# A change to a kernel

A Trainium2 kernel in raw Bass. Each change is traced through the code before it is run; then its result is given, and at the end why.

## The inputs

From the reference program:

~~~python
D_MODEL = 1024
BATCH = 1
SEQ = 2048
DEPTH = 1
D_MIX = D_MODEL
D_REC = D_MIX // 2
D_ATT = D_MIX - D_REC
N_LRU_BLOCKS = 8
LRU_BLOCK = D_REC // N_LRU_BLOCKS
LRU_C = 8.0
CONV_WIDTH = 4
HEAD_DIM = 64
N_HEADS = D_ATT // HEAD_DIM
DILATED_PATTERNS = ((128, 1), (512, 4), (2048, 16))
ROPE_THETA = 10000.0
NORM_EPS = 1e-6
NEG_INF = -1e30
D_IN_PROJ = 2 * D_REC + 4 * D_ATT
SPLIT_IDX = (D_REC, 2 * D_REC, 2 * D_REC + D_ATT, 2 * D_REC + 2 * D_ATT, 2 * D_REC + 3 * D_ATT)
DEPTH_2 = 2
GRID_W = 64
CTX_LEN = 256
BRANCH = 256
MIX_WIDTH = 4 * BRANCH
CONV_K = 3
ATT_HEADS = 4
ATT_KV_HEADS = 2
Q_BLOCK = 128
HG_HEADS = 4
HG_DK = BRANCH // HG_HEADS
HG_DV = BRANCH // HG_HEADS
HG_CHUNK = 64
FN_GROUPS = 4
FN_DIM = BRANCH // FN_GROUPS
EPS = 1e-6
IN_SPLITS = (256, 256, 256, 256,
             256, 128, 128, 256,
             256, 256, 256, 256, 256,
             256, 256)
IN_COLS = 3584
_drawn_inputs = setup_inputs
def setup_inputs(seed=0):
    out = dict(first_inputs(seed))
    for name, value in second_inputs(seed + 1).items():
        if name != "x":
            out[name + "_2"] = value
    return out
def setup_inputs(seed=0):
    import zlib
    import numpy as np
    out = dict(_drawn_inputs(seed))
    spreads = {}
    factors = {'conv_b': 3.954,
     'b_rg_a': 30.417,
     'b_rg_x': 8.0,
     'ctx_2': 8.0,
     'c_ctx_2': 8.0,
     'b_mod_2': 2.754,
     'q_norm_g_2': 8.0,
     'k_norm_g_2': 8.0,
     'hgrn_lb_2': 6.21,
     'hgrn_norm_g_2': 4.027}
    for name, (base, spread) in spreads.items():
        noise = np.random.default_rng([zlib.crc32(name.encode()), seed]).standard_normal(out[name].shape)
        drawn = base * np.exp(spread * noise) if base else spread * noise
        out[name] = __import__('jax').numpy.asarray(drawn.astype(out[name].dtype))
    for name, factor in factors.items():
        out[name] = (out[name] * factor).astype(out[name].dtype)
    return out
~~~

## The kernel

This version passes the check below. Parts that the changes do not touch are left out, as marked.

~~~python
from contextlib import ExitStack, contextmanager
import numpy as np
import concourse.bass as bass
from concourse import mybir
F32 = mybir.dt.float32
F32R = mybir.dt.float32r
I32 = mybir.dt.int32
ALU = mybir.AluOpType
ACT = mybir.ActivationFunctionType
AXX = mybir.AxisListType.X
P = 128
D = 1024
S = 2048
KT = D // P
NT = S // P
CH = 512
GC = 256
EPS = 1e-6
# ... lines 19 to 29 left out
    def at(self, n):
        return self.base + n
class Env:
    def __init__(self, nc, A):
        self.nc, self.A = nc, A
# ... lines 35 to 41 left out
    def sem(self, name):
        if name not in self.sems:
            if self.free:
                self.sems[name] = self.free.pop()
            else:
                self.made += 1
                self.sems[name] = Sem(self.stack.enter_context(self.nc.semaphore(f"{name}_{self.made}")))
        return self.sems[name]
# ... lines 50 to 52 left out
    def stage(self):
        before = set(self.sems)
        yield
        self.retire(*sorted(n for n in self.sems if n not in before and n not in LASTING))
    def sb(self, ctx, name, shape, dt=F32):
        self.n_names += 1
        return ctx.enter_context(self.nc.sbuf_tensor(f"{name}_{self.n_names}", shape, dt))
    def sb_over(self, name, shape, dt, offset):
        self.n_names += 1
        return self.nc.alloc_sbuf_tensor_at(f"{name}_{self.n_names}", shape, dt, offset=offset)
    def banks(self, ctx, name, n):
        self.n_names += 1
        return [ctx.enter_context(self.nc.psum_tensor(f"{name}{i}_{self.n_names}", [P, CH], F32)) for i in range(n)]
    def load_groups(self, eng, upto):
        for g in range(self.loaded, min(upto, len(self.groups))):
            if g >= 2:
                eng.wait_ge(self.sem("w_used").h, g - 1)
            ap, c0 = self.groups[g]
            eng.dma_start(self.wring[:, g % 2, :, :],
                          ap[:, c0:c0 + GC].rearrange("(k p) c -> p k c", p=P)).then_inc(self.sem(f"w_loaded{g % 2}").h, 16)
        self.loaded = max(self.loaded, min(upto, len(self.groups)))
# ... lines 74 to 78 left out
        self.eng, self.sem, self.n = eng, sem, 0
# ... lines 80 to 86 left out
    nc, A = env.nc, env.A
# ... lines 88 to 95 left out
    place, tile, at = {}, 0, 0
    for name, _, n in rows:
# ... lines 98 to 102 left out
    env.place = place
# ... lines 104 to 107 left out
    ld, tr, ev = env.sem("vec_loaded"), env.sem("vec_turned"), env.sem("vec_copied")
# ... lines 109 to 126 left out
        pt = env.banks(ctx, "ps_cols", 1)[0]
        ps2 = pm[3]
        block = ctx.enter_context(nc.Block())
# ... lines 130 to 160 left out
            def turn(g):
                pe.wait_ge(rc.h, 2 * g + 2)
                for m in range(4):
                    mm = pe.transpose(pt[:, 4 * g + m:4 * g + m + 1], row[0:1, g, m * P:(m + 1) * P], env.ident[0:1, 0:1])
                mm.then_inc(tn.h, 1)
# ... lines 166 to 282 left out
def stage_norm(env, hT, pieces, rows=None):
    nc = env.nc
    tiles, groups = [], []
    for src, n, col0, mod in pieces:
# ... lines 287 to 292 left out
    sq, ms, rs, xn, tb = env.sem("x_squared"), env.sem("x_mean"), env.sem("x_rstd"), env.sem("x_normed"), env.sem("x_turned")
    ev = [env.sem("turn_copied_act"), env.sem("turn_copied_dve")]
# ... lines 295 to 298 left out
        junk = env.sb(ctx, "x_junk", [P, 2, D])
        st = env.sb(ctx, "x_stat", [P, 3, len(tiles)])
        ps = [env.banks(ctx, "ps_turn_a", 2), env.banks(ctx, "ps_turn_d", 2)]
        block = ctx.enter_context(nc.Block())
        @block.sync
        def _(sp):
            for i, (src, t) in enumerate(tiles):
                if i < RX and rows is not None:
                    continue
                if i >= RX:
                    sp.wait_ge(tb.h, tb.at(8 * group_of[i - RX] + 8))
                sp.dma_start(x[:, i % RX, :], src[t * P:(t + 1) * P, :]).then_inc(xl[i % RX].h, 16)
            env.load_groups(sp, env.next_group + 2)
# ... lines 312 to 329 left out
        def _(pool):
            for i in range(len(tiles)):
                pool.wait_ge(ms.h, ms.at(i + 1))
                pool.tensor_tensor(st[:, 2, i:i + 1], st[:, 1, i:i + 1], env.mhalf[:, :], ALU.pow).then_inc(rs.h, 1)
# ... lines 334 to 342 left out
            def mean(i):
                dve.wait_ge(sq.h, sq.at(i + 1))
                dve.tensor_scalar(st[:, 1, i:i + 1], st[:, 0, i:i + 1], 1.0 / D, EPS, ALU.mult, ALU.add).then_inc(ms.h, 1)
# ... lines 346 to 358 left out
        def _(pe):
            for gi, (g0, m, col, mod) in enumerate(groups):
                pe.wait_ge(xn.h, xn.at(g0 + m))
                for k in range(KT):
                    n = 4 * gi + k // 2
                    if n >= 2:
                        pe.wait_ge(ev[k % 2].h, ev[k % 2].at(n - 1))
                    for j in range(m):
                        mm = pe.transpose(ps[k % 2][n % 2][:, j * P:(j + 1) * P],
                                          x[:, (g0 + j) % RX, k * P:(k + 1) * P], env.ident[:, :])
                    mm.then_inc(tb.h, 1)
# ... lines 370 to 372 left out
    for s_, c_ in ((sq, n), (ms, n), (rs, n), (xn, n), (tb, 8 * g), (ev[0], 4 * g), (ev[1], 4 * g)):
        s_.base += c_
def stage_recurrent(env, hT, yaT, sumsq, ya_d):
    nc, A = env.nc, env.A
# ... lines 377 to 396 left out
        block = ctx.enter_context(nc.Block())
# ... lines 398 to 498 left out
        def _(pool):
            pool.memset(wg[:, :, :, :], 0.0).then_inc(env.sem("wg_zero").h, 1)
            for c in range(CT):
                pool.wait_ge(sg.h, sg.at((2 * c + 2) * NCH))
                pool.wait_ge(cv.h, cv.at(c + 1))
                pool.tensor_tensor(ii[:, :], ii[:, :], xc[:, :], ALU.mult).then_inc(ix.h, 1)
# ... lines 505 to 539 left out
    for s_, c_ in ((xe, CT * NCH), (ge, CT * NCH), (pm_x, CT * NCH), (pm_g, CT * NCH), (cv, CT), (gm, 2 * CT * NCH),
                   (sg, 2 * CT * NCH), (ab, 2 * CT), (sd, CT), (rt, CT), (ix, CT), (yd, CT), (y2, CT), (ss, CT)):
# ... lines 542 to 551 left out
    fhs, fls, whs, wls, stp = (env.sem(n) for n in ("features_high", "features_low", "weights_high", "weights_low", "step_mm"))
    av, rd, st = env.sem("plain_out"), env.sem("rope_read"), env.sem("rope_sum")
# ... lines 554 to 564 left out
        wl = [env.sb_over("weights_low", [P, KT, CH], F32R, at + B16) for at in w_at]
# ... lines 566 to 569 left out
        pt = env.banks(ctx, "ps_qk", 4)
        block = ctx.enter_context(nc.Block())
        tiles = lambda x: [ps[2 * (x % 2) + i] for i in range(2)]
        @block.sync
        def _(sp):
            for x in range(2 * NC):
                j, q = divmod(x, NC)
                if q == 0:
                    env.load_groups(sp, g0 + 2 * j + 4)
                sp.wait_ge(av.h, av.at(2 * x + 2))
                rows = (v_d, gb_d)[j].rearrange("(t p) c -> p t c", p=P)
                sp.dma_start(rows[:, 2 * q:2 * q + 2, :], vb[j][:, x % NRO, :, :]).then_inc(dv[x % NRO].h, 16)
            env.load_groups(sp, g0 + 8)
            for i in range(NRO):
                sp.wait_ge(dv[i].h, dv[i].at(16 * (2 * NC // NRO)))
        @block.tensor
        def _(pe):
            def turn(y):
                pe.wait_ge(st.h, st.at(2 * (y + 1)))
                for h in range(2):
                    n = 2 * y + h
                    if n >= 4:
                        pe.wait_ge(tc.h, tc.at(n - 3))
                    for pr in range(2):
                        for i in range(2):
                            c = (2 * h + pr) * P
                            mm = pe.transpose(pt[n % 4][:, (2 * pr + i) * P:(2 * pr + i + 1) * P],
                                              a_[:, (2 * y + i) % NRN, c:c + P], env.ident[:, :])
                    mm.then_inc(tq.h, 1)
# ... lines 599 to 733 left out
        def _(pool):
            for r in range(4 * NC):
                pool.wait_ge(rd.h, rd.at(r + 1))
                pool.tensor_tensor(a_[:, r % NRN, :], a_[:, r % NRN, :], b_[:, r % 2, :], ALU.add).then_inc(st.h, 1)
    for s_, c_ in ((fhs, NS), (fls, NS), (whs, 16), (wls, 16), (stp, NS), (av, 4 * NC), (rd, 4 * NC), (st, 4 * NC), (tq, 4 * NC),
                   (tc, 4 * NC), (yst, 16 * CT)):
# ... lines 740 to 743 left out
def stage_dilated(env, vspace, QT, KTt, v_d, res_d, mod_d, yaT, ya_d):
# ... lines 745 to 766 left out
    ms = [env.sem("mod2_stored0"), env.sem("mod2_stored1")]
    yld = env.sem("ya_loaded")
    with ExitStack() as ctx:
        V = vspace[:, :, :].rearrange("p (b x) s -> p b (x s)", b=2).rearrange("p b (t c) -> p b t c", c=H1 * HD)
# ... lines 771 to 780 left out
        pt = env.banks(ctx, "ps_pt", 2)
        pv = env.banks(ctx, "ps_pv", 2)
        block = ctx.enter_context(nc.Block())
# ... lines 784 to 845 left out
            def turn(u):
                w = plan[u][5]
                pe.wait_ge(ex.h, ex.at(4 * (u + 1)))
                for b in range(2):
                    if u >= 1:
                        c = (tc0, tc1)[b]
                        pe.wait_ge(c.h, c.at(u))
                    for j in range(2):
                        for x in range(w):
                            mm = pe.transpose(pt[b][:, (j * w + x) * P:(j * w + x + 1) * P],
                                              pr[:, u % 2, 2 * b + j, x * P:(x + 1) * P], env.ident[:, :])
                    mm.then_inc(tm.h, 1)
# ... lines 858 to 966 left out
    for s_, c_ in (*((ml[i], 16 * len(range(i, MH, NM))) for i in range(NM)), (mu, MH), (mk, U), (cw, 1), (yld, 16 * CT), (ms[0], 16 * MH), (ms[1], 16 * MH),
                   (smm, U), (sm_, 4 * U), (ex, 4 * U), (tm, 2 * U), (tc0, U), (tc1, U), (pvm, U), (pvc, U),
                   (vl[0], 32), (vl[1], 16), (rs[0], 16 * (U // 4)), (rs[1], 16 * (U // 4))):
        s_.base += c_
def stage_output1(env, yaT, sumsq, res_d, gb_d, gate, h_d, gate_d, mod_d):
    nc, A = env.nc, env.A
# ... lines 973 to 978 left out
    wl = [env.sem(f"wo_loaded{i}") for i in range(4)]
    whs, wls, rai, ra = env.sem("wo_high"), env.sem("wo_low"), env.sem("ra_mean"), env.sem("ra_ready")
    mn, wx, rm, ad, yb = (env.sem(n) for n in ("min_ready", "weight_exp", "rows_weighted", "rows_added", "yb_done"))
    yah, yal, tm, tch, tcl = (env.sem(n) for n in ("ya_high", "ya_low", "yb_turned", "yb_high", "yb_low"))
    sqy, iny, pwy, sqm, inm, pwm = (env.sem(n) for n in ("yb_sq", "yb_mean", "yb_rstd", "mix_sq", "mix_mean", "mix_rstd"))
    mma, mmb, pa, pb, st = (env.sem(n) for n in ("out_a", "out_b", "out_a_scaled", "out_b_added", "out_sum"))
# ... lines 985 to 987 left out
        whi = env.sb(ctx, "w_out_high", [P, KT, D], F32R)
        wlo = env.sb(ctx, "w_out_low", [P, KT, D], F32R)
# ... lines 990 to 995 left out
        junk = env.sb(ctx, "junk", [P, o + D])
# ... lines 997 to 1011 left out
        block = ctx.enter_context(nc.Block())
# ... lines 1013 to 1076 left out
            def turn(t):
                pe.wait_ge(yb.h, yb.at(t + 1))
                if t >= 1:
                    pe.wait_ge(tcl.h, tcl.at(t))
                for j in range(4):
                    mm = pe.transpose(pT[:, j * P:(j + 1) * P], ybn[:, t % 2, j * P:(j + 1) * P], env.ident[:, :])
                mm.then_inc(tm.h, 1)
# ... lines 1084 to 1243 left out
    for s_, c_ in (*((x, 32) for x in wl), (whs, KT), (wls, KT), (rai, 1), (ra, 1), (mn, NT), (wx, NT), (rm, NT), (ad, 2 * NT),
                   (yb, NT), (yah, NT), (yal, NT), (tm, NT), (tch, NT), (tcl, NT), (sqy, NT), (iny, NT), (pwy, NT), (sqm, NT),
                   (inm, NT), (pwm, NT), (mma, NT), (mmb, NT), (pa, 2 * NT), (pb, 2 * NT), (st, NT), (mu, 1), (md, 32), (gcs, 2),
                   (gtn, 1), (gdn, 64), *((hs[i], 16 * len(range(i, NT, NX))) for i in range(NX)),
                   *((ld[i], 64 * len(range(i, NT, NB))) for i in range(NB)),
                   *((xld[i], 16 * len(range(i, NT, NB))) for i in range(NB))):
        s_.base += c_
CTX = 256
W = S + CTX
# ... lines 1253 to 1257 left out
        self.env, self.hT, self.jobs, self.g0 = env, hT, jobs, env.next_group
# ... lines 1259 to 1262 left out
        self.wl = env.sb(ctx, "weights_low", [P, KT, GC], F32R)
        self.ps = env.banks(ctx, "ps_proj", 8)
        names = ("features_high", "features_low", "weights_high", "weights_low", "step_mm")
        self.fhs, self.fls, self.whs, self.wls, self.stp = (env.sem(n) for n in names)
# ... lines 1267 to 1277 left out
        env, KS, NB = self.env, self.KS, self.NB
# ... lines 1279 to 1301 left out
        env, KS, NB = self.env, self.KS, self.NB
# ... lines 1303 to 1328 left out
        env, KS, NB = self.env, self.KS, self.NB
# ... lines 1330 to 1362 left out
        for s_, c_ in ((self.fhs, n), (self.fls, n), (self.whs, 2 * g), (self.wls, 2 * g), (self.stp, n)):
            s_.base += c_
        for e, s_ in self.out.items():
# ... lines 1366 to 1371 left out
        block = ctx.enter_context(nc.Block())
# ... lines 1373 to 1381 left out
        def _(sp):
            env.load_groups(sp, proj.g0 + 3 + 1)
        @block.tensor
        def _(pe):
            proj.tensor(pe)
        @block.scalar
        def _(act):
            proj.scalar(act, take)
        @block.vector
        def _(dve):
            proj.vector(dve, None)
# ... lines 1393 to 1395 left out
def stage_hgrn_scan(env, layer, d, hT, qT, vN, oT, out_ctx):
    nc, A = env.nc, env.A
# ... lines 1398 to 1402 left out
    PH, SKEW, RS = 11, 5, 8
# ... lines 1404 to 1409 left out
    with ExitStack() as ctx:
# ... lines 1411 to 1416 left out
        st = env.sb(ctx, "state", [P, 2, RS, HD])
# ... lines 1418 to 1423 left out
        block = ctx.enter_context(nc.Block())
# ... lines 1425 to 1434 left out
        def _(sp):
            env.load_groups(sp, g + 1 + 1)
# ... lines 1437 to 1471 left out
            def turn(s, pr):
                n = steps[s][1]
                pe.wait_ge(up[pr].h, up[pr].at(ups(s + 1)))
                if s + 1 < NSTEP:
                    pe.wait_ge(sg[pr].h, sg[pr].at(2 * s + 4))
                for i in range(n):
                    mm = pe.transpose(pf[pr][:, i * P:(i + 1) * P], kb[:, s % 2, pr, i * P:(i + 1) * P], env.ident[:, :])
                mm.then_inc(tm[pr].h, 1)
# ... lines 1480 to 1595 left out
        def _(dve):
# ... lines 1597 to 1613 left out
            def keep(s, pr, ph):
# ... lines 1615 to 1618 left out
                for h in range(2):
# ... lines 1620 to 1622 left out
                    ins = dve.copy_predicated(dst, mask, src)
                ins.then_inc(cp[pr].h, 1)
            for pr, s, ph in slots():
                col, n = steps[s]
# ... lines 1627 to 1669 left out
        for s_, c_ in ((pj, NSTEP), (sg, 2 * NSTEP), (fl, 2 * NSTEP if layer == 1 else 0), (pd, 7 * NSTEP), (sc, 8 * (NSTEP - off)),
                       (up, ups(NSTEP)), (cp, 6 * (NSTEP - off)), (ca, 2 * (NSTEP - off)), (tm, NSTEP), (tc, NSTEP),
                       (um, NSTEP), (su, WT), (om, NSTEP - off), (oc, NSTEP - off), (qs, NSTEP - off)):
# ... lines 1673 to 1675 left out
def stage_hgrn_norm(env, layer, oT, zT, chunks):
    nc = env.nc
    units = [(pr, c) for pr in range(2) for c in chunks]
    sq, mm_, rt, rc, sd, yo = (env.sem(n) for n in ("o_squared", "o_mean", "o_root", "o_recip", "o_scaled", "o_gated"))
    with ExitStack() as ctx:
# ... lines 1681 to 1683 left out
        block = ctx.enter_context(nc.Block())
        gains = env.cols("hgrn_norm_g_2", 4)
        @block.scalar
        def _(act):
            for u in range(len(units) + 1):
                if u < len(units):
# ... lines 1690 to 1692 left out
                    act.activation(o2[:, u % 2, 0:n], oT[:, pr, c0:c0 + n], ACT.Square).then_inc(sq.h, 1)
                if u >= 1:
# ... lines 1695 to 1699 left out
                    act.activation(rr[:, v % 2, 0:n], ps[v % 2][:, 0:n], ACT.Sqrt, bias=env.eps[:, :]).then_inc(rt.h, 1)
        @block.tensor
        def _(pe):
            for u, (pr, (c0, n)) in enumerate(units):
                pe.wait_ge(sq.h, sq.at(u + 1))
                if u >= 2:
                    pe.wait_ge(rt.h, rt.at(u - 1))
                pe.matmul(ps[u % 2][:, 0:n], env.headmean[:, :], o2[:, u % 2, 0:n], start=True, stop=True).then_inc(mm_.h, 1)
        @block.vector
        def _(dve):
            for u, (pr, (c0, n)) in enumerate(units):
                o = oT[:, pr, c0:c0 + n]
                dve.wait_ge(rt.h, rt.at(u + 1))
                dve.reciprocal(rr[:, u % 2, 0:n], rr[:, u % 2, 0:n]).then_inc(rc.h, 1)
                dve.wait_ge(rc.h, rc.at(u + 1))
                dve.scalar_tensor_tensor(out=o, in0=o, scalar=gains[:, 2 * layer + pr:2 * layer + pr + 1],
                                         in1=rr[:, u % 2, 0:n], op0=ALU.mult, op1=ALU.mult).then_inc(sd.h, 1)
        @block.gpsimd
        def _(pool):
            for u, (pr, (c0, n)) in enumerate(units):
                o = oT[:, pr, c0:c0 + n]
                pool.wait_ge(sd.h, sd.at(u + 1))
                pool.tensor_tensor(o, o, zT[:, pr, c0:c0 + n], ALU.mult).then_inc(yo.h, 1)
    for s_ in (sq, mm_, rt, rc, sd, yo):
        s_.base += len(units)
def stage_qkv2(env, layer, hT, q_d, room, spare, KA, KB, VN, qtiles):
    nc, A = env.nc, env.A
# ... lines 1727 to 1729 left out
    NQ, NK = 3, 4
    mmd, nrm, rp, st = env.sem("proj_mm"), env.sem("qk_normed"), env.sem("rope_read"), env.sem("rope_sum")
    sq, mn, pw, vv = env.sem("qk_sq"), env.sem("qk_mean"), env.sem("qk_rstd"), env.sem("v_kept")
    tq, kh, kl = env.sem("k_turned"), env.sem("k_high"), env.sem("k_low")
    qs = [env.sem(f"q_stored{i}") for i in range(NQ)]
    with ExitStack() as ctx:
# ... lines 1736 to 1739 left out
        take, at = {}, 0
# ... lines 1741 to 1744 left out
        nn, ta, tb, qn, nat = ring("nn", 2), ring("ta", 2), ring("tb", 2), ring("qn", NQ), ring("nat", NK)
        cs = spare[:, 0:64 * NT].rearrange("p (i t e) -> p i t e", i=2, t=NT)
        ps = env.banks(ctx, "ps_proj", 4)
        pt = env.banks(ctx, "ps_k", NK)
        block = ctx.enter_context(nc.Block())
        ld = env.sem("axial_loaded")
        @block.sync
        def _(sp):
            sp.dma_start(cs[:, :, :, :], A["k_axial"]).then_inc(ld.h, 16)
            sp.dma_start(gn[:, 0, :], A["q_norm_g_2"][layer:layer + 1, :].to_broadcast([P, HD])).then_inc(ld.h, 16)
            sp.dma_start(gn[:, 1, :], A["k_norm_g_2"][layer:layer + 1, :].to_broadcast([P, HD])).then_inc(ld.h, 16)
            env.load_groups(sp, g0 + 2)
            for t in range(qtiles):
                sp.wait_ge(st.h, st.at(t + 1))
                sp.dma_start(q_d[t * P:(t + 1) * P, :], qn[:, t % NQ, :]).then_inc(qs[t % NQ].h, 16)
            env.load_groups(sp, g0 + 2 + 1)
            for i in range(NQ):
                sp.wait_ge(qs[i].h, qs[i].at(16 * len(range(i, qtiles, NQ))))
        @block.tensor
        def _(pe):
            def turn(u):
                g, t, nh = units[u]
                if g == 0:
                    return
                pe.wait_ge(st.h, st.at(u + 1))
                if t >= NK:
                    pe.wait_ge(kl.h, kl.at(t - NK + 1))
                for kv in range(2):
                    mm = pe.transpose(pt[t % NK][:, kv * P:(kv + 1) * P], nat[:, t % NK, kv * P:(kv + 1) * P], env.ident[:, :])
                mm.then_inc(tq.h, 1)
            for u, (g, t, nh) in enumerate(units):
                w = env.group_here(pe, g0 + g)
                if u >= 4:
                    pe.wait_ge(nrm.h, nrm.at(u - 3))
                    pe.wait_ge(sq.h, sq.at(u - 3))
# ... lines 1780 to 1784 left out
                mm.then_inc(mmd.h, 1)
                if u + 1 == NU or units[u + 1][0] != g:
                    pe.wait_ge(mmd.h, mmd.at(u + 1))
# ... lines 1788 to 1793 left out
        def _(act):
            def high(u):
# ... lines 1796 to 1806 left out
                act.activation(KA[HD:P, 1, ts], pt[t % NK][HD:P, P:2 * P], ACT.Copy).then_inc(kh.h, 1)
# ... lines 1808 to 1810 left out
            for u, (g, t, nh) in enumerate(units):
                act.wait_ge(mmd.h, mmd.at(u + 1))
                if u >= 2:
                    act.wait_ge(mn.h, mn.at(u - 1))
                act.activation(s2[:, u % 2, 0:nh * HD], ps[u % 4][:, 0:nh * HD], ACT.Square).then_inc(sq.h, 1)
# ... lines 1816 to 1822 left out
        def _(dve):
            link = Link(dve, env.sem("dve_chain"))
            dve.wait_ge(ld.h, ld.at(48))
            def mean(u):
                nh = units[u][2]
                dve.wait_ge(sq.h, sq.at(u + 1))
                link(dve.tensor_reduce(ss[:, 0, u, 0:nh], s2[:, u % 2, 0:nh * HD].rearrange("p (h e) -> p h e", e=HD),
                                       AXX, ALU.add))
                dve.tensor_scalar(ss[:, 1, u, 0:nh], ss[:, 0, u, 0:nh], 1.0 / HD, EPS, ALU.mult, ALU.add).then_inc(mn.h, 1)
# ... lines 1832 to 1841 left out
            for u, (g, t, nh) in enumerate(units):
# ... lines 1843 to 1847 left out
                dve.wait_ge(pw.h, pw.at(u + 1))
                if u >= 2:
                    dve.wait_ge(st.h, st.at(u - 1))
# ... lines 1851 to 1855 left out
                if t >= NT:
                    dve.tensor_tensor(v3(ta), v3(nn), gn[:, g, None, :].to_broadcast([P, nh, HD]), ALU.mult)
                    dve.memset(tb[:, u % 2, 0:w], 0.0).then_inc(rp.h, 1)
                else:
# ... lines 1860 to 1865 left out
                    dve.tensor_tensor(v4(tb)[:, :, :, 1], v4(nn)[:, :, :, 0], sinv, ALU.mult).then_inc(rp.h, 1)
# ... lines 1867 to 1872 left out
        def _(pool):
            def add(u):
# ... lines 1875 to 1881 left out
                dst = (qn[:, t % NQ, :] if g == 0 else nat[:, t % NK, :]).rearrange("p (h x e) -> p h x e", x=2, e=HD)
                twice = lambda a: a[:, u % 2, 0:w].rearrange("p (h e) -> p h e", e=HD)[:, :, None, :].to_broadcast([P, nh, 2, HD])
                pool.tensor_tensor(dst, twice(ta), twice(tb), ALU.add).then_inc(st.h, 1)
            for u, (g, t, nh) in enumerate(units):
                pool.wait_ge(mn.h, mn.at(u + 1))
                pool.tensor_tensor(ss[:, 2, u, 0:nh], ss[:, 1, u, 0:nh], env.mhalf[:, :].to_broadcast([P, nh]), ALU.pow)\
                    .then_inc(pw.h, 1)
# ... lines 1889 to 1891 left out
    for s_, c_ in ((mmd, NU), (nrm, NU), (rp, NU), (st, NU), (sq, NU), (mn, NU), (pw, NU), (vv, WT), (tq, WT), (kh, 2 * WT),
                   (kl, WT), (ld, 48), *((qs[i], 16 * len(range(i, qtiles, NQ))) for i in range(NQ))):
        s_.base += c_
    env.next_group += 2
def stage_attend(env, hT, q_d, room, KA, KB, VN, aT, spare, with_ctx, zchunks):
# ... lines 1897 to 1930 left out
    with ExitStack() as ctx:
# ... lines 1932 to 1953 left out
        def _(sp):
            for n in range(2 * G):
                if n >= 1:
                    sp.wait_ge(qt.h, qt.at(n))
                tile = groups[n // 2][0] // P + n % 2
                sp.dma_start(qd[:, :], q_d[tile * P:(tile + 1) * P, :]).then_inc(ql.h, 16)
                if n == 0:
                    env.load_groups(sp, g0 + 1 + 1)
# ... lines 1962 to 2084 left out
        def _(act):
# ... lines 2086 to 2111 left out
            for s, (g, j) in enumerate(slots):
# ... lines 2113 to 2116 left out
                act.activation(pT[s % 3], sT[s % 2][:, :, :], ACT.Exp, scale=HD ** -0.5).then_inc(ex.h, 1)
# ... lines 2118 to 2146 left out
        def _(dve):
# ... lines 2148 to 2152 left out
            def maxima(g, x):
                t, i, c, key, n = parts[g][x]
                dve.wait_ge(mxm.h, mxm.at(chunk0[g] + x + 1))
                if i is None:
                    ins = dve.tensor_reduce(part[:, g % 2, t, c, :].rearrange("p (v i) -> p v i", v=2),
                                            pM[:, :, 0:2 * n].rearrange("p v (i c) -> p v i c", i=2), AXX, ALU.max)
                else:
                    ins = dve.tensor_reduce(part[:, g % 2, t, c, :].rearrange("p (v i) -> p v i", v=2)[:, :, i],
                                            pM[:, :, 0:n], AXX, ALU.max)
                ins.then_inc(mxr.h, 1)
# ... lines 2163 to 2168 left out
            def finish(g, x):
                cs = slice(x * P, (x + 1) * P)
                dve.wait_ge(dn.h, dn.at(g + 1))
                ins = dve.reciprocal(px[:, cs], px[:, cs])
                if x == 3:
                    ins.then_inc(rc.h, 1)
# ... lines 2175 to 2204 left out
def stage_fourier(env, hT, uT, yT, with_ctx, zt_d):
# ... lines 2206 to 2209 left out
    mmd, ev = env.sem("proj_mm"), env.sem("proj_out")
# ... lines 2211 to 2219 left out
    with ExitStack() as ctx:
# ... lines 2221 to 2257 left out
        def _(pe):
            def project(u):
                g, m, (c0, n), dst = units[u]
                w = env.group_here(pe, g0 + g)
                if u >= 2:
                    pe.wait_ge(ev.h, ev.at(u - 1))
# ... lines 2264 to 2266 left out
                mm.then_inc(mmd.h, 1)
                if u + 1 == len(units) or units[u + 1][0] != g:
                    pe.wait_ge(mmd.h, mmd.at(u + 1))
# ... lines 2270 to 2292 left out
            pe.wait_ge(ev.h, ev.at(half))
# ... lines 2294 to 2329 left out
        def _(act):
            def project_out(u):
                g, m, (c0, n), dst = units[u]
                act.wait_ge(mmd.h, mmd.at(u + 1))
                out, src = dst[:, m, c0:c0 + n], ps[u % 2][:, 0:n]
                if g == 0 and c0 < S:
                    out = dst[:, m, 0:S].rearrange("p (b t a) -> p t b a", b=NB, a=8)[:, c0 // P:(c0 + n) // P]
                    src = src.rearrange("p (t b a) -> p t b a", b=NB, a=8)
                act.activation(out, src, ACT.Copy if g == 0 else ACT.Silu).then_inc(ev.h, 1)
# ... lines 2339 to 2364 left out
        def _(dve):
# ... lines 2366 to 2370 left out
            dve.wait_ge(ev.h, ev.at(len(units)))
# ... lines 2372 to 2376 left out
            if with_ctx:
# ... lines 2378 to 2381 left out
                for m in range(2):
                    dve.tensor_tensor(yT[:, m, S:W], yT[:, m, S:W], pc[m][:, 0:CTX], ALU.mult).then_inc(c_ev.h, 1)
# ... lines 2384 to 2394 left out
def stage_conv(env, layer, hT, yT, with_ctx):
# ... lines 2396 to 2400 left out
    with ExitStack() as ctx:
# ... lines 2402 to 2408 left out
        def _(sp):
            env.load_groups(sp, proj.g0 + 4)
        @block.tensor
        def _(pe):
            proj.tensor(pe)
        @block.scalar
        def _(act):
            def take(act, g, chunk, banks):
                c0, n = chunk
                x = chunks.index(chunk)
                if g == 3 and x >= 1:
                    act.wait_ge(gt.h, gt.at(x))
                for m, bank in enumerate(banks):
                    if g == 0:
                        ins = act.activation(yT[:, m, c0:c0 + n], bank[:, 0:n], ACT.Copy)
                    else:
                        ins = act.activation(zb[:, m, 0:n], bank[:, 0:n], ACT.Silu)
                return ins
            proj.scalar(act, take)
        @block.gpsimd
        def _(pool):
            for x, (c0, n) in enumerate(chunks):
                pool.wait_ge(act_out.h, act_out.at(N + x + 1))
                pool.wait_ge(dve_out.h, dve_out.at(N + x + 1))
                y = yT[:, :, c0:c0 + n]
                pool.tensor_tensor(y, y, zb[:, :, 0:n], ALU.mult).then_inc(gt.h, 1)
        @block.vector
        def _(dve):
            link = Link(dve, env.sem("dve_chain"))
            def take(dve, g, chunk, banks):
# ... lines 2439 to 2441 left out
                for m, bank in enumerate(banks):
                    y = yT[:, m, c0:c0 + n]
                    ins = dve.tensor_tensor(y, y if g == 1 else tmp[:, m, 0:n], bank[:, 0:n], ALU.mult)
                return ins
            def taps(g, x, k0):
# ... lines 2447 to 2450 left out
                if x == 0 and k0 == 0:
                    dve.wait_ge(dve_out.h, dve_out.at(N))
                    for j in range(1, N):
                        c = chunks[j][0]
                        ins = dve.tensor_copy(edge[:, :, j:j + 1], yT[:, :, c - 1:c])
                    link(ins)
# ... lines 2457 to 2459 left out
                y, t = yT[:, m, :], tmp[:, m, :]
# ... lines 2461 to 2466 left out
                                                  op0=ALU.mult, op1=ALU.add))
                r = n if c0 + n not in (S, W) else n - 1
                link(dve.scalar_tensor_tensor(out=t[:, 0:r], in0=y[:, c0 + 1:c0 + 1 + r], scalar=wc(2), in1=t[:, 0:r],
                                              op0=ALU.mult, op1=ALU.add))
            proj.vector(dve, take, taps)
# ... lines 2472 to 2500 stand in the diff
            for k in range(KT):
                if k >= 4:
                    sp.wait_ge(wls.h, wls.at(k - 3))
                if k in (2, 3):
                    for v in range(2):
                        r = 2 * P + v * P + (k - 2) * HD
# ... lines 2507 to 2513 stand in the diff
            for i in range(NTI + 1):
                if i < NTI:
# ... lines 2516 to 2531 stand in the diff
                pe.wait_ge(yls.h, yls.at(i + 1))
                for half in range(2):
                    sl = slice(half * CH, (half + 1) * CH)
                    for k in range(KT):
                        if i == 0 and half == 0:
                            pe.wait_ge(wls.h, wls.at(k + 1))
                        for n, (y, w) in enumerate(((yh, whi), (yh, wlo), (yl, whi))):
# ... lines 2539 to 2544 stand in the diff
            def low(i):
                col = tiles[i][3]
                dve.wait_ge(yhs.h, yhs.at(i + 1))
                if i >= 2:
# ... lines 2549 to 2554 stand in the diff
                if k == 0:
                    low(0)
            dve.wait_ge(gl.h, gl.at(16 * (len(pieces) + (1 if final else 0))))
# ... lines 2558 to 2563 stand in the diff
                for half in range(2):
                    sl = slice(half * CH, (half + 1) * CH)
                    ins = dve.tensor_tensor(t_[:, sl], ps[i % 2][half][:, :], g_[:, gi, sl], ALU.mult)
                ins.then_inc(gd.h, 1)
# ... lines 2568 to 2579 stand in the diff
            def high(i):
                col = tiles[i][3]
# ... lines 2582 to 2587 stand in the diff
                act.activation(whi[:, k, :], raw[:, k % 4, :], ACT.Copy).then_inc(whs.h, 1)
# ... lines 2589 to 2608 stand in the diff
        xl[i].base += n
        hs[i].base += n
def stage_gqa(env, layer, hT, q_d, room, spare, VN, aT, qtiles, with_ctx, zchunks):
    with ExitStack() as ctx:
        KA = env.sb(ctx, "k_split", [P, 2, W], F32R)
        KB = env.sb(ctx, "k_high_ones", [P, 2, W], F32R)
        with env.stage():
            stage_qkv2(env, layer, hT, q_d, room, spare, KA, KB, VN, qtiles)
        with env.stage():
            stage_attend(env, hT, q_d, room, KA, KB, VN, aT, spare, with_ctx, zchunks)
def program(nc, A, upto=99, layers=(0, 1), skip1=False):
    env = Env(nc, A)
    env.next_group = 0
    with env.stack:
        top = env.stack
        env.cols = lambda key, n: env.vcols[:, env.place[key][0], env.place[key][1]:env.place[key][1] + n]
        env.ident = env.sb(top, "ident", [P, P])
        env.vcols = env.sb(top, "vcols", [P, 2, P])
        env.ones = env.sb(top, "ones", [P, P])
# ... lines 2628 to 2641 left out
        gate_d = [[nc.dram_tensor(f"gate{l}{v}", [1, D], F32, kind="Internal").ap() for v in range(2)] for l in range(2)]
# ... lines 2643 to 2646 left out
        with ExitStack() as one:
# ... lines 2648 to 2655 left out
            with ExitStack() as pr:
                hT = env.sb(pr, "h_t", [P, KT, S])
                with ExitStack() as tables:
# ... lines 2659 to 2667 left out
                    stage_norm(env, hT, [(A["x"][0], NT, 0, (m[:, 0, 0, :], m[:, 0, 1, :]))], x_rows)
                    first.close()
                    stage_recurrent(env, hT, yaT, sumsq, ya_d)
                    with ExitStack() as qk:
                        env.q_at = nc.sbuf_base
                        QT = env.sb(qk, "q_t", [P, 4, S])
                        KTt = env.sb(qk, "k_t", [P, 4, S])
                        stage_qkvg(env, hT, QT, KTt, v_d, gb_d)
                        stage_dilated(env, hT, QT, KTt, v_d, res_d, mod_d, yaT, ya_d)
            with env.stage():
                stage_output1(env, yaT, sumsq, res_d, gb_d, gate, h_d, gate_d, mod_d)
        if upto == 1:
            return
        env.retire("mod2_w0", "mod2_w1", "mod2_w2", "mod2_used", "mod2_kept", "mod2_vectors", "mod2_stored0", "mod2_stored1", "xa_out", "ga_out", "conv_done", "gate_mm", "gate_act", "xa_mm", "ga_mm", "decay_done", "decay_sq",
                   "root_done", "gated_in", "score_mm", "score_min", "prob_exp", "prob_turned",
                   "prob_copied_act", "prob_copied_dve", "pv_mm", "pv_copied")
        zt_d = nc.dram_tensor("t2_rows", [P, 16, 2 * GC], F32, kind="Internal").ap()
        q_d = nc.dram_tensor("q_rows", [W, 4 * P], F32, kind="Internal").ap()
        h1_d = nc.dram_tensor("h1_rows", [S, D], F32, kind="Internal").ap()
        c1_d = nc.dram_tensor("c1_rows", [CTX, D], F32, kind="Internal").ap()
        rows = [(h_d, A["ctx_2"][0]), (h1_d, c1_d)]
        for l in layers:
# ... lines 2690 to 2707 stand in the diff
                    with env.stage():
                        stage_hgrn_scan(env, l, d, hT, yT[:, 0:2, :], vN, yT[:, 4:6, :], with_ctx)
                with env.stage():
                    stage_hgrn_norm(env, l, yT[:, 4:6, :], yT[:, 6:8, :], chunks)
                stage_gqa(env, l, hT, q_d, yT[:, 0:2, :].rearrange("p a s -> p (a s)"), yT[:, 6, :],
                          yT[:, 7, :].rearrange("p (t c) -> p t c", c=P), yT[:, 2:4, :], qtiles, with_ctx, chunks)
                with env.stage():
                    stage_fourier(env, hT, yT[:, 0:2, :], yT[:, 6:8, :], with_ctx, zt_d)
# ... lines 2716 to 2726 stand in the diff
    mask1 = np.zeros((P, 2 * P), np.float32)
    mask1[:, :P][i[None, :] < i[:, None]] = BIG
    mask1[:, P:][i[None, :] > i[:, None]] = BIG
    invf = (np.float32(10000.0) ** (-np.arange(32, dtype=np.float32) / np.float32(32))).astype(np.float32)[None]
    lev = np.zeros((P, 2, 6, P // 2), np.float32)
# ... lines 2732 to 2746 left out
    two = lambda m: np.kron(np.eye(2), m)
# ... lines 2748 to 2755 left out
    scale = 1 / np.sqrt(S * HD)
# ... lines 2757 to 2783 left out
~~~

## The check

Each version is built for the chip and then run in the instruction-level simulator with its race detector on. The run must end, and the outputs must be finite and agree with the reference within bounds. A version can fail by a data race, a semaphore race, a deadlock, NaN or inf, wrong values, a read of memory that it has not written, or a refusal by the build. The simulator fills memory that was never written with NaN and refuses most reads of bytes that still belong to an earlier tile.

## Change 1, to the kernel above

~~~diff
--- before.py
+++ after.py
@@ -2472,29 +2472,38 @@
             link.close()
     gt.base += N
     proj.close()
-def stage_output2(env, yT, w_ap, pieces, final):
+def stage_output2(env, yT, w_ap, pieces, final, at=None):
     nc, A = env.nc, env.A
-    tiles = [(src, dst, t, col0 + t * P, gi) for gi, (src, dst, n, col0, _) in enumerate(pieces) for t in range(n)]
+    tiles = [(src, dst, t, col0 + t * P, gi) for gi, (src, dst, n, col0, *_) in enumerate(pieces) for t in range(n)]
     NTI = len(tiles)
     wl, gl = [env.sem(f"wo_loaded{i}") for i in range(4)], env.sem("gate_loaded")
     xl = [env.sem(f"o2_x{i}") for i in range(2)]
     hs = [env.sem(f"o2_stored{i}") for i in range(2)]
     mmd, gd, ad, sq, ms, pw, fn = (env.sem(n) for n in ("out_mm", "out_gated", "out_added", "fin_sq", "fin_mean", "fin_rstd", "fin_done"))
     last = fn if final else ad
+    xns, tb = env.sem("h_normed"), env.sem("h_turned")
+    ev = [env.sem("turn_copied_act"), env.sem("turn_copied_dve")]
     whs, wls, yhs, yls = (env.sem(n) for n in ("w_high", "w_low", "y_high", "y_low"))
     with ExitStack() as ctx:
         g_ = env.sb(ctx, "gates", [P, len(pieces), D])
         x = env.sb(ctx, "x_res", [P, 2, D])
         t_ = env.sb(ctx, "gated", [P, D])
-        junk = env.sb(ctx, "junk", [P, D]) if final else None
+        junk = env.sb(ctx, "junk", [P, D])
+        xn = None if final else env.sb(ctx, "h_normed", [P, 2, D])
         fg = env.sb(ctx, "final_gain", [P, D]) if final else None
-        yh = env.sb(ctx, "y_high", [P, 2, KT, P], F32R)
         yl = env.sb(ctx, "y_low", [P, 2, KT, P], F32R)
-        whi = env.sb(ctx, "w_out_high", [P, KT, D], F32R)
-        wlo = env.sb(ctx, "w_out_low", [P, KT, D], F32R)
+        if at is None:
+            yh = env.sb(ctx, "y_high", [P, 2, KT, P], F32R)
+            whi = env.sb(ctx, "w_out_high", [P, KT, D], F32R)
+            wlo = env.sb(ctx, "w_out_low", [P, KT, D], F32R)
+        else:
+            yh = env.sb_over("y_high", [P, 2, KT, P], F32R, at)
+            whi = env.sb_over("w_out_high", [P, KT, D], F32R, at + 8 * D)
+            wlo = env.sb_over("w_out_low", [P, KT, D], F32R, at + 40 * D)
         raw = env.wring.rearrange("p a k c -> p (a k c)").rearrange("p (s c) -> p s c", s=4)
         st = env.sb(ctx, "fin_stat", [P, 3, NTI])
         ps = [env.banks(ctx, f"ps_o{i}", 2) for i in range(2)]
+        pt = None if final else [env.banks(ctx, f"ps_turn{i}", 2) for i in range(2)]
         block = ctx.enter_context(nc.Block())
         @block.sync
         def _(sp):
@@ -2507,7 +2516,7 @@
                         sp.dma_start(raw[HD * v:HD * (v + 1), k % 4, :], w_ap[r:r + HD, :]).then_inc(wl[k % 4].h, 16)
                 else:
                     sp.dma_start(raw[:, k % 4, :], w_ap[k * P:(k + 1) * P, :]).then_inc(wl[k % 4].h, 16)
-            for i, (_, _, _, _, gd_) in enumerate(pieces):
+            for i, (_, _, _, _, gd_, _) in enumerate(pieces):
                 sp.dma_start(g_[:, i, :], gd_.to_broadcast([P, D])).then_inc(gl.h, 16)
             if final:
                 sp.dma_start(fg[:, :], A["final_g_2"].rearrange("(a d) -> a d", a=1).to_broadcast([P, D])).then_inc(gl.h, 16)
@@ -2516,16 +2525,31 @@
                     src, dst, t, col, gi = tiles[i]
                     if i >= 2:
                         sp.wait_ge(hs[i % 2].h, hs[i % 2].at(16 * (i // 2)))
+                        if not final:
+                            sp.wait_ge(xns.h, xns.at(i - 1))
                     sp.dma_start(x[:, i % 2, :], src[t * P:(t + 1) * P, :]).then_inc(xl[i % 2].h, 16)
                 if i >= 1:
                     v = i - 1
                     src, dst, t, col, gi = tiles[v]
                     sp.wait_ge(last.h, last.at(v + 1))
                     sp.dma_start(dst[t * P:(t + 1) * P, :], x[:, v % 2, :]).then_inc(hs[v % 2].h, 16)
+                    if v == 1 and not final:
+                        sp.wait_ge(wls.h, wls.at(KT))
+                        env.load_groups(sp, env.next_group + 2)
             for i in range(2):
                 sp.wait_ge(hs[i].h, hs[i].at(16 * len(range(i, NTI, 2))))
         @block.tensor
         def _(pe):
+            def turn(v):
+                pe.wait_ge(xns.h, xns.at(v + 1))
+                if v >= 2:
+                    for e in ev:
+                        pe.wait_ge(e.h, e.at(v - 1))
+                for half in range(2):
+                    for j in range(4):
+                        k = 4 * half + j
+                        mm = pe.transpose(pt[v % 2][half][:, j * P:(j + 1) * P], xn[:, v % 2, k * P:(k + 1) * P], env.ident[:, :])
+                    mm.then_inc(tb.h, 1)
             for i, (src, dst, t, col, gi) in enumerate(tiles):
                 if i >= 2:
                     pe.wait_ge(gd.h, gd.at(i - 1))
@@ -2539,6 +2563,11 @@
                             mm = pe.matmul(ps[i % 2][half][:, :], y[:, i % 2, k, :], w[:, k, sl],
                                            start=(k == 0 and n == 0), stop=(k == KT - 1 and n == 2))
                 mm.then_inc(mmd.h, 1)
+                if not final and i >= 2:
+                    turn(i - 2)
+            if not final:
+                for v in range(NTI - 2, NTI):
+                    turn(v)
         @block.vector
         def _(dve):
             link = Link(dve, env.sem("dve_chain"))
@@ -2549,6 +2578,22 @@
                     dve.wait_ge(mmd.h, mmd.at(i - 1))
                 dve.tensor_tensor(yl[:, i % 2, :, :], yT[:, :, col:col + P], yh[:, i % 2, :, :].bitcast(F32), ALU.subtract)\
                    .then_inc(yls.h, 1)
+            def mean(v):
+                dve.wait_ge(sq.h, sq.at(v + 1))
+                dve.tensor_scalar(st[:, 1, v:v + 1], st[:, 0, v:v + 1], 1.0 / D, EPS, ALU.mult, ALU.add).then_inc(ms.h, 1)
+            def normed(v):
+                dve.wait_ge(pw.h, pw.at(v + 1))
+                if v >= 2:
+                    dve.wait_ge(tb.h, tb.at(2 * (v - 1)))
+                dve.tensor_scalar(xn[:, v % 2, :], x[:, v % 2, :], st[:, 2, v:v + 1], None, ALU.mult).then_inc(xns.h, 1)
+            def turned(v):
+                mod, col = pieces[tiles[v][4]][5], tiles[v][3]
+                dve.wait_ge(tb.h, tb.at(2 * v + 2))
+                for j in range(4):
+                    k = 4 + j
+                    ins = dve.tensor_scalar(yT[:, k, col:col + P], pt[v % 2][1][:, j * P:(j + 1) * P], mod[0][:, k:k + 1],
+                                            mod[1][:, k:k + 1], ALU.mult, ALU.add)
+                ins.then_inc(ev[1].h, 1)
             for k in range(KT):
                 dve.wait_ge(whs.h, whs.at(k + 1))
                 dve.tensor_tensor(wlo[:, k, :], raw[:, k % 4, :], whi[:, k, :].bitcast(F32), ALU.subtract).then_inc(wls.h, 1)
@@ -2558,6 +2603,8 @@
             for i, (src, dst, t, col, gi) in enumerate(tiles):
                 if i + 1 < NTI:
                     low(i + 1)
+                if not final and i >= 1:
+                    mean(i - 1)
                 dve.wait_ge(mmd.h, mmd.at(i + 1))
                 if i >= 1:
                     dve.wait_ge(ad.h, ad.at(i))
@@ -2568,12 +2615,21 @@
                 dve.wait_ge(gd.h, gd.at(i + 1))
                 dve.wait_ge(xl[i % 2].h, xl[i % 2].at(16 * (i // 2 + 1)))
                 dve.tensor_tensor(x[:, i % 2, :], x[:, i % 2, :], t_[:, :], ALU.add).then_inc(ad.h, 1)
+                if not final and i >= 1:
+                    normed(i - 1)
+                if not final and i >= 2:
+                    turned(i - 2)
                 if final:
                     dve.wait_ge(sq.h, sq.at(i + 1))
                     dve.tensor_scalar(st[:, 1, i:i + 1], st[:, 0, i:i + 1], 1.0 / D, EPS, ALU.mult, ALU.add).then_inc(ms.h, 1)
                     dve.wait_ge(pw.h, pw.at(i + 1))
                     dve.scalar_tensor_tensor(out=x[:, i % 2, :], in0=x[:, i % 2, :], scalar=st[:, 2, i:i + 1], in1=fg[:, :],
                                              op0=ALU.mult, op1=ALU.mult).then_inc(fn.h, 1)
+            if not final:
+                mean(NTI - 1)
+                normed(NTI - 1)
+                for v in range(NTI - 2, NTI):
+                    turned(v)
             link.close()
         @block.scalar
         def _(act):
@@ -2582,6 +2638,13 @@
                 if i >= 2:
                     act.wait_ge(mmd.h, mmd.at(i - 1))
                 act.activation(yh[:, i % 2, :, :], yT[:, :, col:col + P], ACT.Copy).then_inc(yhs.h, 1)
+            def turned(v):
+                mod, col = pieces[tiles[v][4]][5], tiles[v][3]
+                act.wait_ge(tb.h, tb.at(2 * v + 1))
+                for k in range(4):
+                    ins = act.activation(yT[:, k, col:col + P], pt[v % 2][0][:, k * P:(k + 1) * P], ACT.Identity,
+                                         bias=mod[1][:, k:k + 1], scale=mod[0][:, k:k + 1])
+                ins.then_inc(ev[0].h, 1)
             high(0)
             for k in range(KT):
                 act.wait_ge(wl[k % 4].h, wl[k % 4].at(16 * (k // 4 + 1 + (k % 4 in (2, 3)))))
@@ -2589,20 +2652,23 @@
             for i in range(NTI):
                 if i + 1 < NTI:
                     high(i + 1)
-                if final:
-                    act.wait_ge(ad.h, ad.at(i + 1))
-                    if i >= 1:
-                        act.wait_ge(sq.h, sq.at(i))
-                    act.activation(junk[:, :], x[:, i % 2, :], ACT.Square, accum_out=st[:, 0, i:i + 1]).then_inc(sq.h, 1)
-        if final:
-            @block.gpsimd
-            def _(pool):
-                for i in range(NTI):
-                    pool.wait_ge(ms.h, ms.at(i + 1))
-                    pool.tensor_tensor(st[:, 2, i:i + 1], st[:, 1, i:i + 1], env.mhalf[:, :], ALU.pow).then_inc(pw.h, 1)
-    f = NTI if final else 0
-    for s_, c_ in (*((x, 48 if i in (2, 3) else 32) for i, x in enumerate(wl)), (whs, KT), (wls, KT), (yhs, NTI), (yls, NTI), (gl, 16 * (len(pieces) + (1 if final else 0))), (mmd, NTI), (gd, NTI), (ad, NTI), (sq, f), (ms, f),
-                   (pw, f), (fn, f)):
+                act.wait_ge(ad.h, ad.at(i + 1))
+                if i >= 1:
+                    act.wait_ge(sq.h, sq.at(i))
+                act.activation(junk[:, :], x[:, i % 2, :], ACT.Square, accum_out=st[:, 0, i:i + 1]).then_inc(sq.h, 1)
+                if not final and i >= 2:
+                    turned(i - 2)
+            if not final:
+                for v in range(NTI - 2, NTI):
+                    turned(v)
+        @block.gpsimd
+        def _(pool):
+            for i in range(NTI):
+                pool.wait_ge(ms.h, ms.at(i + 1))
+                pool.tensor_tensor(st[:, 2, i:i + 1], st[:, 1, i:i + 1], env.mhalf[:, :], ALU.pow).then_inc(pw.h, 1)
+    f, r = (NTI, 0) if final else (0, NTI)
+    for s_, c_ in (*((x, 48 if i in (2, 3) else 32) for i, x in enumerate(wl)), (whs, KT), (wls, KT), (yhs, NTI), (yls, NTI), (gl, 16 * (len(pieces) + (1 if final else 0))), (mmd, NTI), (gd, NTI), (ad, NTI), (sq, NTI), (ms, NTI),
+                   (pw, NTI), (fn, f), (xns, r), (tb, 2 * r), (ev[0], r), (ev[1], r)):
         s_.base += c_
     for i in range(2):
         n = 16 * len(range(i, NTI, 2))
@@ -2690,18 +2756,25 @@
             tag = f"l{l}"
             h_in, c_in = rows[l]
             with ExitStack() as lay:
-                env.y_at = nc.sbuf_base
-                yT = env.sb(lay, "y_t", [P, KT, W])
                 feat = ExitStack()
-                hT = env.sb(feat, "h_t", [P, KT, W])
+                h_at = nc.sbuf_base
+                if l == layers[0]:
+                    env.y_at = h_at
+                    yT = env.sb(lay, "y_t", [P, KT, W])
+                    hT = env.sb(feat, "h_t", [P, KT, W])
+                else:
+                    hT = env.sb(lay, "h_t", [P, KT, W])
+                    env.y_at = nc.sbuf_base
+                    yT = env.sb(lay, "y_t", [P, KT, W])
                 m = env.mods[tag]
                 with_ctx = l == 0
                 chunks = CHUNKS if with_ctx else CHUNKS[:-1]
                 qtiles = WT if with_ctx else NT
                 vN = yT[:, 2:4, :].rearrange("p a (t c) -> p (a t) c", c=GC)
-                with env.stage():
-                    stage_norm(env, hT, [(h_in, NT, 0, (m[:, 0, 0, :], m[:, 0, 1, :])),
-                                         (c_in, CTX // P, S, (m[:, 1, 0, :], m[:, 1, 1, :]))])
+                if l == layers[0]:
+                    with env.stage():
+                        stage_norm(env, hT, [(h_in, NT, 0, (m[:, 0, 0, :], m[:, 0, 1, :])),
+                                             (c_in, CTX // P, S, (m[:, 1, 0, :], m[:, 1, 1, :]))])
                 with env.stage():
                     stage_hgrn_in(env, hT, yT[:, 0:2, :], vN, yT[:, 6:8, :], chunks)
                 for d in range(2):
@@ -2716,11 +2789,12 @@
                 with env.stage():
                     stage_conv(env, l, hT, yT[:, 0:2, :], with_ctx)
                 feat.close()
-                pieces = [(h_in, A["out"] if l == 1 else h1_d, NT, 0, gate_d[l][0])]
+                n = env.mods[f"l{min(l + 1, 1)}"]
+                pieces = [(h_in, A["out"] if l == 1 else h1_d, NT, 0, gate_d[l][0], (n[:, 0, 0, :], n[:, 0, 1, :]))]
                 if with_ctx:
-                    pieces.append((c_in, c1_d, CTX // P, S, gate_d[l][1]))
+                    pieces.append((c_in, c1_d, CTX // P, S, gate_d[l][1], (n[:, 1, 0, :], n[:, 1, 1, :])))
                 with env.stage():
-                    stage_output2(env, yT, A["w_out_2"][l], pieces, final=l == 1)
+                    stage_output2(env, yT, A["w_out_2"][l], pieces, final=l == 1, at=h_at if l == 1 else None)
 def constants():
     i = np.arange(P)
     ident = np.eye(P, dtype=np.float32)
~~~

### Trace

1. Hunks in order.
 - `stage_output2` gains `at=None`, semaphores `h_normed`, `h_turned`, `turn_copied_act/dve`, buffers `junk` (always) and `xn`, four PSUM banks `pt`, and overlays of `yh`, `whi`, `wlo` at `at`.
 - Sync: six-field pieces, an extra wait on `xns` before an `x` reload, and `load_groups` after tile 1's store.
 - PE: `turn(v)`, two tiles behind.
 - DVE: `mean`, `normed`, `turned`.
 - ACT: `turned`; `Square` now also runs in the non-final case.
 - Pool: `pow` in both cases. Base increments change.
 - `program`: layer 1's `hT` sits at `h_at`, its `yT` follows, and `stage_norm` runs only for the first layer. Pieces carry modulations.

2. Tuple shapes. `tiles` unpacks `(src, dst, n, col0, *_)` and the gate loop unpacks six fields. Both `pieces` entries now have six, and `[5]` is the pair. `n` inside the comprehension is local. For l=0, `env.mods["l1"]` is selected, the set the removed layer-1 norm used: v=0 for columns 0..2047, v=1 for columns 2048..2303. Matches.

3. Does layer 1's `hT` hold anything? No instruction writes it under that name. Layer 0 allocates `yT` first, at `h_at`; layer 1 allocates `hT` first, at the base restored once `lay` closes. Both are [P, 8, 2304] F32, 73728 bytes per partition. `turned(v)` writes k=0..3 (ACT) and k=4..7 (DVE) at `col:col+P` for 18 tiles: 16 for x and 2 for context, columns 0..2303. Every byte is written before the Block ends, at the same physical address. These are plain address allocations, so the reads find written data. An allocator-side ownership check would be the only objection, and no printed line shows one.

4. In-place overwrite of `yT`. Could `turned(v)` land before columns v are read? Readers are ACT `high(v)` and DVE `low(v)`. PE's matmul v waits `yls.at(v+1)`, and `low(v)` waits `yhs.at(v+1)`. The gated product waits `mmd.at(v+1)`, then comes `ad`, ACT's `Square`, `ms`, `pw`, `xns`, PE's transposes, and `tb`. Both reads are ordered before both writes. `high(i+1)` touches other columns only.

5. PSUM. `ps` takes 4 banks and `pt` 4, which makes 8; each is [P,512] F32, one bank. ACT reads `pt[v%2][0]`, DVE reads `pt[v%2][1]`, so they never share a bank. PE rewriting at v=2 waits both `ev` at 1, i.e. turned(0); at v=17 it waits 16, i.e. turned(15). `tb` is 2v+1 after half 0 and 2v+2 after half 1; the tensor-engine page of the Trainium skill says matmuls complete in program order, so 2v+1 identifies half 0. No collision.

6. `xn` ring. `normed(2)` waits `tb.at(2)`, both halves of turn(0). `normed(17)` waits 32, turn(15). Slot v%2 is free each time.

7. `x` ring. Load i=2 waits store 0 (`hs.at(16)`) and `xns.at(1)`, normed(0). ACT's `Square` of x0 precedes normed(0) through sq, ms and pw. At i=17 it waits `xns.at(16)`, normed(15). The store and `Square` both only read. Closed.

8. Same-engine DVE dependencies. The vector page of the Trainium skill warns that a scalar read right after its write on the same engine is stale without a semaphore. `normed` reads `st[:,2]` written by Pool behind `pw`; `mean` reads `st[:,0]` behind `sq`; `x` is ordered through the `ad`→`sq`→`pw` chain. `junk` rewrites wait `sq.at(i)`. ACT's `turned` reads `pt` and modulation columns only.

9. Deadlock at the first trips. DVE i=0: `low(1)` needs ACT's high(1), which has no wait beyond the weights; then mmd 1, ad 1. ACT squares tile 0. DVE i=1: `low(2)` needs high(2), which waits mmd 1; `mean(0)` needs sq 1; mmd 2; ad 2; `normed(0)` needs pw 1. Sync at i=2 loads x2 after xns 1. Does x1 depend on it? No: x1 loads at i=1 without waiting.

10. Middle trip i=5. PE matmul 5 needs gd 4 (DVE i=3) and yls 6 (DVE i=4). turn(3) needs xns 4 (DVE i=4) and ev 2, i.e. turned(1), done at trip 3 on both engines. DVE i=5: `normed(4)` needs tb 6, i.e. turn(2), PE trip 4; `turned(3)` needs tb 8, PE trip 5. ACT trip 5 needs ad 6, issued before DVE's turned(3), then tb 7. No cycle.

11. Last trips. PE after matmul 17 does turn(15), then turn(16) needing xns 17 from DVE trip 17, then turn(17) needing xns 18. DVE's tail runs mean(17) (sq 18), normed(17) (tb 32), then turned(16) and turned(17). ACT's tail matches. Pool needs ms 18. Everything terminates.

12. Weight prefetch. `raw` is a view of `wring`. The new `load_groups` runs after `wls.at(KT)`. Each `wls` follows `whs`, so ACT and DVE have read all of `raw`, and every `raw` DMA has landed. Two groups are requested, `next_group + 2`, exactly what the skipped norm requested. Their `w_used` waits concern groups used before this block. It is issued before the hgrn block needs it.

13. Bases. Non-final: sq, ms, pw = 18, xns 18, tb 36, ev 18 each, fn 0. Final: xns, tb and ev 0, fn 16. All equal the increments, and shared `turn_copied_*` names are used only through `.at`.

14. Overlay in layer 1: `yh` 0..8191, `whi` 8192..40959, `wlo` 40960..73727. It ends exactly at the 73728 bytes of `hT`, which is dead after conv. `yT` starts there and is untouched.

15. Space in layer 0: yT 73728, g 8192, x 8192, t 4096, junk 4096, xn 8192, yl 8192, yh 8192, w 65536, st 216, giving 188632; `wring` 16384 makes 205016. The SBUF page of the Trainium skill gives about 208 KiB usable, leaving about 7,800 for the top-level buffers. Printed ones are ident 512, vcols 1024, ones 512; the rest are left out, so the total cannot be formed. This is the main residual.

16. Weighing. Every new wait has a producer, and no shared buffer lacks an order. The riskiest access is the in-place `turned` write to `yT`, closed by `dve.wait_ge(mmd.h, mmd.at(i + 1))` in the chain to `tb`. Left over are the tight layer-0 space and the reuse of `yT` bytes under the name `hT`. The forecast is a pass.

Verdict before the run: it passes the check (chance of passing: 80 in 100).

### Result

The version read memory that it had not written, or went out of bounds.

~~~text
RuntimeError: Attempt to read data for sbuf tensor h_t_197 (id: 155) accessed memory that's potentially conflicting with
  - y_t_110 (line 59, 
~~~

## Trying a fix

The message, cut after "(line 59, ", says that a read through `h_t_197` met bytes still belonging to `y_t_110`. Layer 0's `turned` writes the normed features through `yT`. The changed `else` branch then allocates a new `h_t` at `h_at` for layer 1. With `stage_norm` skipped, nothing writes through that handle before the layer reads it. Step 3 got the address and bytes right, but dismissed ownership. A repair has to read through the handle that wrote. Allocating the first `yT` in `top` and using it as layer 1's `hT` keeps the norm fused and the handle allocated across both layers; a copy would add work. The final stage's overlays at `h_at` are written before they are read, so they need no mending.

~~~diff
--- before.py
+++ after.py
@@ -2753,4 +2753,6 @@
         c1_d = nc.dram_tensor("c1_rows", [CTX, D], F32, kind="Internal").ap()
         rows = [(h_d, A["ctx_2"][0]), (h1_d, c1_d)]
+        h_at = nc.sbuf_base
+        kept = env.sb(top, "y_t", [P, KT, W])
         for l in layers:
             tag = f"l{l}"
@@ -2758,11 +2760,10 @@
             with ExitStack() as lay:
                 feat = ExitStack()
-                h_at = nc.sbuf_base
                 if l == layers[0]:
                     env.y_at = h_at
-                    yT = env.sb(lay, "y_t", [P, KT, W])
+                    yT = kept
                     hT = env.sb(feat, "h_t", [P, KT, W])
                 else:
-                    hT = env.sb(lay, "h_t", [P, KT, W])
+                    hT = kept
                     env.y_at = nc.sbuf_base
                     yT = env.sb(lay, "y_t", [P, KT, W])
~~~

All 18 tiles write columns 0..2303 of `kept`, and layer 1 reads that same tensor, so ownership agrees. The addresses and the space total stay as they were: 73728 bytes at `h_at`, then the layer's second tensor. The semaphore order is untouched. What remains is a fault in layer 1 that this one hid, such as the final overlays over a tensor still allocated, or left-out users of `env.y_at`; a pass is the likelier outcome. Chance of passing: 85 in 100.

The patched version passed the check.

The run confirms that one tensor for writer and reader ends the refusal, and that it hid no second fault under this check; the patched version was not run on a chip. Addresses and instruction order stay as they were, so the patch only quiets the check and gives up no part of the change. `at=h_at if l == 1` remains to be mended for `layers=(1,)`, where the overlays would cover `yT` itself.

## Why change 1 failed

The check's text decides the case: the simulator "refuses most reads of bytes that still belong to an earlier tile", and equal addresses do not move ownership to a new tensor. Before the change, layer 1's own `stage_norm` wrote its `hT` through that tensor before any read. By the code, a chip would find the intended values at those addresses, so only the checker objects.

The trace in hindsight. Step 3 was wrong in its conclusion. It found that no instruction writes `hT` under that name, then closed on "These are plain address allocations, so the reads find written data". It left ownership as "the only objection, and no printed line shows one", although the check's own text states the rule. Two separate `env.sb` calls and the skipped norm were enough to predict the refusal.

Step 16 then listed the reuse under the name `hT` as left over and still forecast a pass. Step 15's sum of 205016 bytes recounts correctly, and its space worry did not come about, since the version was built and ran. The orderings in steps 4 to 7 hold, and the patched version keeps those lines. The overlays in step 14 differ from the failing case: `yh`, `whi` and `wlo` are each written under their own name before they are read.

To carry over. When a change drops a producer and hands its data on through a freed tensor reallocated at the same address, check that the first read uses the tensor object that was written. Equal addresses and complete coverage do not satisfy this simulator's ownership rule.
